# A change to a kernel

A Trainium2 kernel in raw Bass. Each change is traced through the code before it is run; then its result is given, and at the end why.

## The inputs

From the reference program:

~~~python
D_MODEL = 1024
BATCH = 1
SEQ = 2048
DEPTH = 1
CONV_WIDTH = 1024
CONV_KERNEL = 31
N_HEADS = 8
QK_NOPE_DIM = 128
QK_ROPE_DIM = 64
V_DIM = 128
Q_LORA_RANK = 256
KV_LORA_RANK = 256
ATTN_WIDTH = N_HEADS * V_DIM
ROPE_THETA = 10000.0
Q_BLOCK = 128
EPS = 1e-6
IN_SIZES = (
    CONV_WIDTH,
    CONV_WIDTH,
    CONV_WIDTH,
    Q_LORA_RANK,
    KV_LORA_RANK,
    QK_ROPE_DIM,
    ATTN_WIDTH,
    D_MODEL,
    D_MODEL,
)
IN_COLS = 3 * CONV_WIDTH + Q_LORA_RANK + KV_LORA_RANK + QK_ROPE_DIM + ATTN_WIDTH + 2 * D_MODEL
kernel_name = 'hybrid_conformer_mla_block'
_drawn_inputs = setup_inputs
def setup_inputs(seed: int = 0) -> dict:
    key = jax.random.key(seed)
    ks = jax.random.split(key, 24)
    f32 = jnp.float32
    def nrm(k, shape, fan_in, mult=1.0):
        return jax.random.normal(k, shape, f32) * (mult * fan_in ** -0.5)
    def gain(k, shape):
        return 1.0 + 0.02 * jax.random.normal(k, shape, f32)
    x = jax.random.normal(ks[0], (BATCH, SEQ, D_MODEL), f32)
    c = jax.random.normal(ks[1], (BATCH, D_MODEL), f32)
    offsets = jax.random.randint(ks[2], (BATCH, 1), 0, 2048, jnp.int32)
    positions = (offsets + jnp.arange(SEQ, dtype=jnp.int32)[None, :]).astype(jnp.int32)
    return {
        'x': x,
        'c': c,
        'positions': positions,
        'w_ada': nrm(ks[3], (DEPTH, D_MODEL, 3 * D_MODEL), D_MODEL, 0.5),
        'b_ada': 0.02 * jax.random.normal(ks[4], (DEPTH, 3 * D_MODEL), f32),
        'norm_w': gain(ks[5], (DEPTH, D_MODEL)),
        'w_in': nrm(ks[6], (DEPTH, D_MODEL, IN_COLS), D_MODEL),
        'conv_w': nrm(ks[7], (DEPTH, CONV_KERNEL, CONV_WIDTH), CONV_KERNEL),
        'conv_b': 0.02 * jax.random.normal(ks[8], (DEPTH, CONV_WIDTH), f32),
        'conv_ln_w': gain(ks[9], (DEPTH, CONV_WIDTH)),
        'conv_ln_b': 0.02 * jax.random.normal(ks[10], (DEPTH, CONV_WIDTH), f32),
        'w_conv_out': nrm(ks[11], (DEPTH, CONV_WIDTH, D_MODEL), CONV_WIDTH),
        'q_norm_w': gain(ks[12], (DEPTH, Q_LORA_RANK)),
        'w_uq': nrm(ks[13], (DEPTH, Q_LORA_RANK, N_HEADS * (QK_NOPE_DIM + QK_ROPE_DIM)), Q_LORA_RANK),
        'kv_norm_w': gain(ks[14], (DEPTH, KV_LORA_RANK)),
        'w_ukv': nrm(ks[15], (DEPTH, KV_LORA_RANK, N_HEADS * (QK_NOPE_DIM + V_DIM)), KV_LORA_RANK),
        'w_attn_out': nrm(ks[16], (DEPTH, ATTN_WIDTH, D_MODEL), ATTN_WIDTH),
        'w_out': nrm(ks[17], (DEPTH, D_MODEL, D_MODEL), D_MODEL),
        'final_norm_w': gain(ks[18], (D_MODEL,)),
    }
def setup_inputs(seed=0):
    import zlib
    import numpy as np
    out = dict(_drawn_inputs(seed))
    spreads = {}
    factors = {'b_ada': 8.0,
     'norm_w': 8.0,
     'conv_b': 28.959,
     'conv_ln_w': 39.264,
     'conv_ln_b': 39.882,
     'q_norm_w': 8.0,
     'w_uq': 5.661,
     'kv_norm_w': 8.0,
     'final_norm_w': 8.573}
    for name, (base, spread) in spreads.items():
        noise = np.random.default_rng([zlib.crc32(name.encode()), seed]).standard_normal(out[name].shape)
        drawn = base * np.exp(spread * noise) if base else spread * noise
        out[name] = __import__('jax').numpy.asarray(drawn.astype(out[name].dtype))
    for name, factor in factors.items():
        out[name] = (out[name] * factor).astype(out[name].dtype)
    return out
~~~

## The kernel

This version passes the check below. Parts that the changes do not touch are left out, as marked.

~~~python
from contextlib import ExitStack
import concourse.bass as bass
from concourse import mybir
ALU = mybir.AluOpType
ACT = mybir.ActivationFunctionType
AX = mybir.AxisListType
F32 = mybir.dt.float32
F32R = mybir.dt.float32r
BF16 = mybir.dt.bfloat16
I32 = mybir.dt.int32
P = 128
D = 1024
KT = D // P
S = 2048
TC = 512
NC_ = S // TC
TAPS = 31
H = 8
NOPE, ROPE, VD = 128, 64, 128
LAT = 256
LT = LAT // P
CONVW = 1024
C_VAL, C_GLU, C_AGATE = 0, CONVW, 2 * CONVW
C_CQ = 3 * CONVW
C_CKV = C_CQ + LAT
C_KPE = C_CKV + LAT
C_BGATE = C_KPE + ROPE
C_GA = C_BGATE + D
C_GB = C_GA + D
QH = NOPE + ROPE
KVH = NOPE + VD
EPS = 1e-6
NEG = -1e30
R_C, R_NORM, R_BADA, R_CONVB, R_LNW, R_LNB, R_QN, R_KVN, R_END = 0, 8, 16, 40, 48, 56, 64, 66, 68
def split3(pe, out, wh, wl, xh, xl, first, last):
    pe.matmul(out, wh, xh, start=first, stop=False)
    pe.matmul(out, wh, xl, start=False, stop=False)
    return pe.matmul(out, wl, xh, start=False, stop=last)
class Kernel:
    def __init__(self, nc, ctx, ins, out):
        self.nc, self.out = nc, out
        self.x, self.c, self.positions, self.freqs = ins["x"], ins["c"], ins["positions"], ins["freqs"]
        self.w_ada, self.b_ada, self.norm_w, self.w_in = ins["w_ada"], ins["b_ada"], ins["norm_w"], ins["w_in"]
        self.conv_w, self.conv_b = ins["conv_w"], ins["conv_b"]
        self.conv_ln_w, self.conv_ln_b = ins["conv_ln_w"], ins["conv_ln_b"]
        self.q_norm_w, self.kv_norm_w, self.w_uq, self.w_ukv = (
            ins["q_norm_w"], ins["kv_norm_w"], ins["w_uq"], ins["w_ukv"])
        self.w_conv_out, self.w_attn_out, self.w_out = ins["w_conv_out"], ins["w_attn_out"], ins["w_out"]
        self.final_norm_w = ins["final_norm_w"]
        dram = lambda n, s, d: nc.dram_tensor(n, s, d).ap()
        self.gate_dram = dram("gate_dram", [P, D], F32)
        self.ckv_dram = dram("ckv_dram", [2, P, LT, S], F32)
        self.kr_dram = dram("kr_dram", [2, ROPE, S], F32)
        self.trig_dram = dram("trig_dram", [P, S], F32)
        self.agate_dram = dram("agate_dram", [D, S], F32)
        self.bgate_dram = dram("bgate_dram", [D, S], F32)
        self.ga_dram = dram("ga_dram", [D, S], F32)
        self.gb_dram = dram("gb_dram", [D, S], F32)
        self.conv_dram = dram("conv_dram", [D, S], F32)
        self.qlat_dram = dram("qlat_dram", [NC_, P, 2, LT, TC], F32)
        self.v_dram = dram("v_dram", [H * P, S // P, VD], F32)
        self.attn_dram = dram("attn_dram", [D, S], F32)
        self.yb_dram = dram("yb_dram", [D, S], F32)
        self.merged_dram = dram("merged_dram", [D, S], F32)
        sb = lambda n, s, d: ctx.enter_context(nc.sbuf_tensor(n, s, d))
        self.ident = sb("ident", [P, P], F32)
        self.ident16 = sb("ident16", [P, P], BF16)
        self.mask = sb("mask", [P, P], BF16)
        self.mean_mat = sb("mean_mat", [P, P], F32)
        self.eps = sb("eps", [P, 1], F32)
        self.prm_t = sb("prm_t", [P, R_END], F32)
        self.taps_t = sb("taps_t", [P, KT * TAPS], F32)
        self.cact = sb("cact", [P, KT], F32)
def setup_phase(k):
    nc = k.nc
# ... lines 76 to 81 stand in the diff
        sb = lambda n, s, d: ctx.enter_context(nc.sbuf_tensor(n, s, d))
        sem = lambda n: ctx.enter_context(nc.semaphore(n))
        prm = sb("prm", [R_END, P], F32)
        taps_buf = sb("taps", [P, D], F32)
        taps = taps_buf[0:TAPS, :]
        sq = taps_buf[:, 0:D // 2].bitcast(BF16)
        wada = [sb(f"wada{i}", [P, KT, WCOLS], F32) for i in range(W_SLOTS)]
        xs = [sb(f"xs{i}", [P, D], F32) for i in range(X_SLOTS)]
        ss = sb("ss", [P, TT], F32)
        full = [sb(f"full{i}", [P, TC], F32) for i in range(FULLS)]
        acc = [sb(f"ada_acc{i}", [P, 2, WCOLS], F32) for i in range(2)]
        shift = sb("shift", [P, KT], F32)
        gain = sb("gain", [P, KT], F32)
        ps_par = ctx.enter_context(nc.psum_tensor("ps_par", [P, 512], F32))
        ps_ada = ctx.enter_context(nc.psum_tensor("ps_ada", [P, 2 * KT], F32))
        ps_x = ctx.enter_context(nc.psum_tensor("ps_x", [P, BANKS, TC], F32))
        by_last = [wada[n % W_SLOTS] for n in range(PIECES - W_SLOTS, PIECES)]
        halves = [w[:, h * KT // 2:(h + 1) * KT // 2, :].rearrange("p t n -> p (t n)") for w in by_last for h in range(2)]
        x_at = [x[:] for x in xs] + halves
# ... lines 101 to 111 stand in the diff
        ada_mm = sem("ada_mm")
        ada_step = sem("ada_step")
        ada_vec = sem("ada_vec")
        sums_done = sem("sums_done")
        root_done = sem("root_done")
        rstd_done = sem("rstd_done")
        x_scaled = sem("x_scaled")
        x_turned = sem("x_turned")
        full_done = sem("full_done")
        hi_done = sem("hi_done")
        lo_done = sem("lo_done")
        rows = [(R_C, KT, k.c), (R_NORM, KT, k.norm_w), (R_BADA, 3 * KT, k.b_ada), (R_CONVB, KT, k.conv_b),
                (R_LNW, KT, k.conv_ln_w), (R_LNB, KT, k.conv_ln_b), (R_QN, LT, k.q_norm_w), (R_KVN, LT, k.kv_norm_w)]
        w_ada = k.w_ada.rearrange("o (t p) n -> p (o t) n", p=P)
        w_in = k.w_in.rearrange("o (t p) n -> p (o t) n", p=P)
        x_rows = k.x.rearrange("o (i p) d -> (o i) p d", p=P)
        with nc.Block() as block:
            @block.sync
            def _(sp):
                def ada(n):
                    if n >= W_SLOTS:
                        sp.wait_ge(ada_step, KT * (n - W_SLOTS + 1))
                    sp.dma_start(wada[n % W_SLOTS][:], w_ada[:, :, n * WCOLS:(n + 1) * WCOLS]).then_inc(
                        wada_in[n % W_SLOTS], 16)
                def load_x(i):
                    if i >= REUSED:
                        sp.wait_ge(x_turned, KT * ((i - REUSED) // QB + 1))
# ... lines 139 to 149 stand in the diff
                    ada(n)
                for i in range(QB, X_SLOTS):
                    load_x(i)
                for i in range(2):
                    sp.dma_start(k.raw[i][:], w_in[:, :, C_CQ + i * P:C_CQ + (i + 1) * P]).then_inc(first_in, 16)
                for i in range(X_SLOTS, TT):
                    load_x(i)
                sp.wait_ge(first_in, 32)
            @block.gpsimd
            def _(pool):
                pool.memset(k.ident[:], 0.0).then_inc(consts, 1)
                pool.memset(k.mask[:], 0.0).then_inc(consts, 1)
                pool.memset(k.mean_mat[:], 1.0 / D).then_inc(consts, 1)
                pool.memset(k.eps[:], EPS).then_inc(consts, 1)
                pool.wait_ge(consts, 4)
                pool.affine_select(out=k.ident[:], in_=k.ident[:], compare_op=ALU.not_equal, fill=1.0, base=0,
                                   pattern=[[-1, P]], channel_multiplier=1).then_inc(consts, 1)
                pool.affine_select(out=k.mask[:], in_=k.mask[:], compare_op=ALU.is_ge, fill=NEG, base=0,
                                   pattern=[[-1, P]], channel_multiplier=1).then_inc(consts, 1)
                pool.wait_ge(consts, 6)
                pool.tensor_copy(k.ident16[:], k.ident[:]).then_inc(consts, 1)
                for i in range(TT):
                    pool.wait_ge(rstd_done, i // QB + 1)
                    pool.tensor_scalar(x_at[i], x_at[i], ss[:, i:i + 1], 1.0,
# ... lines 174 to 181 stand in the diff
                        if i:
                            act.wait_ge(sums_done, i)
                        act.activation(sq, x_at[i], ACT.Square,
                                       accum_out=ss[:, i:i + 1]).then_inc(sums_done, 1)
                    s = ss[:, g * QB:(g + 1) * QB]
                    act.wait_ge(sums_done, (g + 1) * QB)
                    act.activation(s, s, ACT.Sqrt, scale=1.0 / D, bias=k.eps[:]).then_inc(root_done, 1)
                act.wait_ge(consts, 4)
                roots(0)
                act.wait_ge(ada_vec, 4)
                for g in range(NC_):
                    for t in range(KT):
                        n = g * KT + t
                        act.wait_ge(x_turned, n + 1)
                        if n >= FULLS:
                            act.wait_ge(lo_done, n - FULLS + 1)
                        act.activation(full[n % FULLS][:], ps_x[:, n % BANKS, :], ACT.Identity,
                                       scale=gain[:, t:t + 1], bias=shift[:, t:t + 1]).then_inc(full_done, 1)
                        if (g, t) in ROOTS_AT:
# ... lines 201 to 209 stand in the diff
                    dve.reciprocal(s, s).then_inc(rstd_done, 1)
                dve.wait_ge(cact_done, 1)
                for n in range(PIECES):
                    dve.wait_ge(wada_in[n % W_SLOTS], 16 * (n // W_SLOTS + 1))
                    if n >= 2:
                        dve.wait_ge(ada_mm, n - 1)
                    for t in range(KT):
                        a, w = acc[n % 2][:, t % 2, :], wada[n % W_SLOTS][:, t, :]
                        if t < 2:
                            ins = dve.tensor_scalar(a, w, k.cact[:, t:t + 1], None, ALU.mult)
                        else:
# ... lines 221 to 228 stand in the diff
                dve.scalar_tensor_tensor(gain[:], ps_ada[:, KT:2 * KT], float(D),
                                         k.prm_t[:, R_BADA + KT:R_BADA + 2 * KT], ALU.mult, ALU.add).then_inc(ada_vec, 1)
                dve.wait_ge(ada_vec, 2)
                dve.tensor_scalar_add(gain[:], gain[:], 1.0).then_inc(ada_vec, 1)
                dve.wait_ge(ada_vec, 3)
                dve.tensor_tensor(gain[:], gain[:], k.prm_t[:, R_NORM:R_NORM + KT], ALU.mult).then_inc(ada_vec, 1)
                for g in range(NC_):
                    for t in range(KT):
                        n = g * KT + t
                        hi, lo = (a[:, t, g * TC:(g + 1) * TC] for a in (k.h_hi, k.h_lo))
                        dve.wait_ge(full_done, n + 1)
                        dve.tensor_copy(hi, full[n % FULLS][:]).then_inc(hi_done, 1)
                        dve.wait_ge(hi_done, n + 1)
                        dve.tensor_tensor(lo, full[n % FULLS][:], hi.bitcast(F32), ALU.subtract).then_inc(lo_done, 1)
                        if (g, t) in ROOTS_AT:
                            invert(ROOTS_AT[g, t])
# ... lines 245 to 256 stand in the diff
                        j = n * (WCOLS // P) + m
                        for h in range(2):
# ... lines 259 to 264 stand in the diff
                        n = g * KT + t
                        if n >= BANKS:
                            pe.wait_ge(full_done, n - BANKS + 1)
                        for j in range(QB):
                            mm = pe.transpose(ps_x[:, n % BANKS, j * P:(j + 1) * P],
                                              x_at[g * QB + j][:, t * P:(t + 1) * P], k.ident[:])
                        mm.then_inc(x_turned, 1)
def projection_phase(k):
    nc = k.nc
    PRE = 5
    PER = 6
    KINDS = ["glu", "val", "ga", "gb", "agate", "bgate"]
    COLS = {"glu": C_GLU, "val": C_VAL, "ga": C_GA, "gb": C_GB, "agate": C_AGATE, "bgate": C_BGATE}
    OUTS = {"ga": k.ga_dram, "gb": k.gb_dram, "agate": k.agate_dram, "bgate": k.bgate_dram}
    FUNC = {"glu": ACT.Sigmoid, "val": ACT.Copy, "ga": ACT.Sigmoid, "gb": ACT.Sigmoid,
            "agate": ACT.Silu, "bgate": ACT.Silu}
    PAD = TAPS - 1
    TWO_PI = 6.283185307179586
    C1 = 6.28125
    C2 = float(round((TWO_PI - C1) * 2.0 ** 20) / 2.0 ** 20)
    C3 = TWO_PI - C1 - C2
    MAGIC = 1.5 * 2.0 ** 23
    PI_BELOW = 3.1415925
    NORM = (R_QN, R_KVN)
    GCOLS = 128
    LAT_TILES = 2 * LT
    N_ANGLE = 9
    KPE_HALF = 2 * TC
    with ExitStack() as ctx:
        sb = lambda n, s, d: ctx.enter_context(nc.sbuf_tensor(n, s, d))
        sem = lambda n: ctx.enter_context(nc.semaphore(n))
        raw = k.raw
        wada0 = sb("wada_gate", [P, KT, GCOLS], F32)
        w_hi = [sb(f"w_hi{i}", [P, KT, P], F32R) for i in range(2)]
        w_lo = [sb(f"w_lo{i}", [P, KT, P], F32R) for i in range(2)]
        u = sb("u", [P, PAD + S], F32)
        acc = sb("acc", [P, S], F32)
        sg = sb("sg", [P, S], F32)
        lat = sb("lat", [P, LT, S], F32)
        stage = lat[:, LT - 1, :].rearrange("p (c n) -> p c n", c=NC_)
        part_hi = sb("part_hi", [P, LT, TC], F32R)
        part_lo = sb("part_lo", [P, LT, TC], F32R)
        freqs = sb("freqs", [P, 2], F32)
        halfpi = sb("halfpi", [P, 1], F32)
        ang, turns = u[:, PAD:], sg[:]
        kpe = lat[:, LT - 1, :]
        sq = acc[:].rearrange("p (i t n) -> p i t n", i=2, t=LT)
        wada = [wada0, ang[:, 0:KT * GCOLS].rearrange("p (t n) -> p t n", t=KT)]
        gate_row, ada_acc = sg[:, 0:D], [sg[:, D + i * P:D + (i + 1) * P] for i in range(2)]
        ps = ctx.enter_context(nc.psum_tensor("ps_proj", [P, 2 * NC_, TC], F32))
        raw_in = [sem(f"raw_in{i}") for i in range(2)]
        hi_made = sem("w_hi_made")
        lo_made = sem("w_lo_made")
        chunk_mm = sem("chunk_mm")
        chunk_out = sem("chunk_out")
        stored = sem("stored")
        glu_used = sem("glu_used")
        conv_tap = sem("conv_tap")
        conv_done = sem("conv_done")
        conv_out = sem("conv_out")
        pos_in = sem("pos_in")
        filled = sem("filled")
        angle_step = sem("angle_step")
        trig_done = sem("trig_done")
        trig_out = sem("trig_out")
        squared = sem("squared")
        summed = sem("summed")
        mean_mm = sem("mean_mm")
        rooted = sem("rooted")
        inverted = sem("inverted")
        scaled = sem("lat_scaled")
        part_hi_done, part_lo_done = sem("part_hi_done"), sem("part_lo_done")
        part_hi_out, part_lo_out = sem("part_hi_out"), sem("part_lo_out")
        kpe_step = sem("kpe_step")
        wada_in = [sem(f"wada_gate_in{i}") for i in range(2)]
        trig_back = sem("trig_back")
        gate_mm = sem("gate_mm")
        gate_read = sem("gate_read")
        gate_out = sem("gate_out")
        ada_step = sem("ada_gate_step")
# ... lines 345 to 348 left out
        def tile_weights(sp, slot, col, step=0, swap=False):
            if swap:
                for to, at, n in ((0, 0, ROPE), (ROPE, ROPE // 2, ROPE // 2), (ROPE + ROPE // 2, 0, ROPE // 2)):
                    sp.dma_start(raw[slot][:, :, to:to + n], w_in[:, :, C_KPE + at:C_KPE + at + n]).then_inc(raw_in[slot], 16)
            else:
                sp.dma_start(raw[slot][:], w_in[:, :, col:min(col + D + P, k.w_in.shape[2])][:, :, bass.ds(step, P)]).then_inc(raw_in[slot], 16)
# ... lines 355 to 357 left out
        with nc.Block() as block:
            @block.sync
            def _(sp):
# ... lines 361 to 368 left out
                for t in range(PRE):
# ... lines 370 to 378 left out
                    if t == 2 * LT:
                        sp.wait_ge(gate_read, D // GCOLS)
# ... lines 381 to 415 left out
            def _(act):
                def split_hi(t_count, slot, raw_need, used):
# ... lines 418 to 420 left out
                    act.activation(w_hi[slot][:], raw[slot][:], ACT.Copy).then_inc(hi_made, 1)
# ... lines 422 to 428 left out
                def square(n):
# ... lines 430 to 432 left out
                    act.activation(sq[:, n % 2], lat[:, :, c * TC:(c + 1) * TC], ACT.Square).then_inc(squared, 1)
                def root(n):
                    act.wait_ge(mean_mm, n + 1)
                    act.activation(sq[:, n % 2, 1, :], ps[:, NC_ + n % NC_, :], ACT.Sqrt, scale=D / LAT,
# ... lines 437 to 494 left out
            def _(pool):
# ... lines 496 to 499 left out
                def split_lo(n_made, slot):
                    pool.wait_ge(hi_made, n_made)
                    pool.tensor_tensor(w_lo[slot][:], raw[slot][:], w_hi[slot][:].bitcast(F32),
                                       ALU.subtract).then_inc(lo_made, 1)
                def gate_piece(n):
# ... lines 505 to 508 left out
                    pool.dma_start(wada[n % 2][:], w_ada[:, :, 2 * D + n * GCOLS:2 * D + (n + 1) * GCOLS]).then_inc(
# ... lines 510 to 521 left out
                for t in range(PRE):
# ... lines 523 to 526 left out
                    if t + 1 in GATE_TILES:
                        n = 4 * GATE_TILES.index(t + 1)
                        for n in range(n + 2, min(n + 6, D // GCOLS)):
# ... lines 530 to 537 left out
            def _(dve):
# ... lines 539 to 553 left out
                def sum_squares(n):
                    dve.wait_ge(squared, n + 1)
                    dve.tensor_tensor(sq[:, n % 2, 0, :], sq[:, n % 2, 0, :], sq[:, n % 2, 1, :],
                                      ALU.add).then_inc(summed, 1)
                def normalise(n):
                    a, c = divmod(n, NC_)
                    root = sq[:, n % 2, 1, :]
# ... lines 561 to 564 left out
                    for t in range(LT):
                        ins = dve.scalar_tensor_tensor(x[:, t, :], x[:, t, :], k.prm_t[:, NORM[a] + t:NORM[a] + t + 1],
                                                       root, ALU.mult, ALU.mult)
                    ins.then_inc(scaled, 1)
                def gate_read_out(n):
                    dve.wait_ge(gate_mm, n + 1)
                    dve.tensor_scalar(gate_row[:, n * P:(n + 1) * P], ps[:, n % NC_, 0:GCOLS], float(D), None,
                                      ALU.mult).then_inc(gate_read, 1)
                def gate_pieces(ns):
                    for n in ns:
# ... lines 575 to 577 left out
                        dve.tensor_scalar(ada_acc[n % 2], k.ident[:], k.prm_t[:, b:b + 1], None,
# ... lines 579 to 581 left out
                        for t in range(KT):
                            if t or n:
                                dve.wait_ge(ada_step, KT * n + t)
                            dve.scalar_tensor_tensor(ada_acc[n % 2], wada[n % 2][:, t, :], k.cact[:, t:t + 1], ada_acc[n % 2],
# ... lines 586 to 613 left out
                with dve.Fori(0, H) as i:
                    dve.wait_ge(glu_used, i + 2)
                    dve.wait_ge(conv_out, i * 16 + 16)
                    tap = lambda n: k.taps_t[:, bass.ds(i * TAPS + n, 1)]
                    dve.tensor_scalar(acc[:], u[:, 0:S], tap(0), k.prm_t[:, bass.ds(i + R_CONVB, 1)],
                                      ALU.mult, ALU.add).then_inc(conv_tap, 1)
                    for n in range(1, TAPS):
                        dve.wait_ge(conv_tap, i * (TAPS - 1) + n)
                        ins = dve.scalar_tensor_tensor(acc[:], u[:, n:n + S], tap(n), acc[:],
                                                       ALU.mult, ALU.add)
                        ins.then_inc(conv_tap if n < TAPS - 1 else conv_done, 1)
            @block.tensor
            def _(pe):
                def tile(slot, lo_need, free_need, means=None, roots=None, gates_before=0, gates_from=None):
                    pe.wait_ge(lo_made, lo_need)
                    for c in range(NC_):
                        if means is not None:
                            for n in ((0, 1) if c == 0 else (c + 1,) if c + 1 < NC_ else ()):
                                pe.wait_ge(summed, means + n + 1)
                                pe.wait_ge(chunk_out, means // NC_ * LT * NC_ + LT * NC_)
                                pe.matmul(ps[:, NC_ + n, :], k.mean_mat[:], sq[:, (means + n) % 2, 0, :],
# ... lines 635 to 642 left out
                        for t in range(KT):
                            mm = split3(pe, out, w_hi[slot][:, t, :], w_lo[slot][:, t, :],
                                        k.h_hi[:, t, c * TC:(c + 1) * TC], k.h_lo[:, t, c * TC:(c + 1) * TC],
                                        t == 0, t == KT - 1)
                        mm.then_inc(chunk_mm, 1)
# ... lines 648 to 661 left out
def value_phase(k):
    nc = k.nc
    V_BANKS = 8
    SLOTS = 3
    QB = TC // P
    HALVES = H * VD // TC
    HH = TC // VD
    TT = S // P
    with ExitStack() as ctx:
        sb = lambda n, s, d: ctx.enter_context(nc.sbuf_tensor(n, s, d))
        sem = lambda n: ctx.enter_context(nc.semaphore(n))
        raw = [sb(f"wv_raw{i}", [P, LT, TC], F32) for i in range(HALVES)]
# ... lines 674 to 676 left out
        ps = ctx.enter_context(nc.psum_tensor("ps_v", [P, V_BANKS, TC], F32))
# ... lines 678 to 694 left out
        with nc.Block() as block:
            @block.sync
            def _(sp):
# ... lines 698 to 701 left out
                for half in range(HALVES):
                    for t in range(LT):
                        sp.dma_start(raw[half][:, t, :].rearrange("p (h n) -> p h n", n=VD),
# ... lines 705 to 709 left out
                def load(to, src):
                    sp.dma_start(to, src).then_inc(next_in, 16)
                    return 1
                v_rows = k.v_dram.rearrange("(h p) j n -> j p h n", p=P)
                for j in range(TT):
# ... lines 715 to 718 left out
                    if j == 0:
                        for to, src in first_weights(k):
                            sp.dma_start(to, src).then_inc(head_in, 16)
# ... lines 722 to 733 left out
            def _(pe):
                for j in range(TT):
                    if j % QB == 0:
                        pe.wait_ge(ckv_in[j // QB], 32)
                    for half in range(HALVES):
# ... lines 739 to 744 left out
                        for t in range(LT):
                            mm = split3(pe, ps[:, m % V_BANKS, :], k.ckv_hi[:, t, q], k.ckv_lo[:, t, q],
                                        w_hi[half][:, t, :], w_lo[half][:, t, :], t == 0, t == LT - 1)
                        mm.then_inc(v_mm, 1)
            @block.scalar
            def _(act):
                for half in range(HALVES):
                    act.wait_ge(raw_in[half], 16 * LT)
                    act.activation(w_hi[half][:], raw[half][:], ACT.Copy).then_inc(w_hi_made, 1)
                copy_half(act, lambda to, src: act.activation(to, src, ACT.Copy), 0)
# ... lines 755 to 757 left out
            def _(dve):
                for half in range(HALVES):
                    dve.wait_ge(w_hi_made, half + 1)
                    dve.tensor_tensor(w_lo[half][:], raw[half][:], w_hi[half][:].bitcast(F32),
                                      ALU.subtract).then_inc(w_lo_made, 1)
                copy_half(dve, lambda to, src: dve.tensor_copy(to, src), 1)
# ... lines 764 to 773 left out
def attention_phase(k):
# ... lines 775 to 853 left out
    with ExitStack() as ctx:
        sb = lambda n, s, d: ctx.enter_context(nc.sbuf_tensor(n, s, d))
        sem = lambda n: ctx.enter_context(nc.semaphore(n))
        qlat, raw, wh, wl = k.qlat, k.head_raw, k.wh, k.wl
# ... lines 858 to 872 left out
        ps = ctx.enter_context(nc.psum_tensor("ps_ring", [P, RING, TC], F32))
        ps_t = ctx.enter_context(nc.psum_tensor("ps_t", [P, 2, TC], F32))
# ... lines 875 to 929 left out
        with nc.Block() as block:
            @block.sync
            def _(sp):
                sp.sem_inc(o_out, O_OUT_CREDIT)
                def weights(q_cols, kv_cols):
                    sp.dma_start(raw[:, :, 0:QH], w_uq[:, :, bass.ds(q_cols, QH)]).then_inc(raw_in, 16)
                    sp.dma_start(raw[:, :, QH:QH + HALF],
                                 w_uq[:, :, NOPE + HALF:][:, :, bass.ds(q_cols, HALF)]).then_inc(raw_in, 16)
                    sp.dma_start(raw[:, :, QH + HALF:QH + ROPE],
                                 w_uq[:, :, NOPE:][:, :, bass.ds(q_cols, HALF)]).then_inc(raw_in, 16)
                    sp.dma_start(raw[:, :, 2 * P:3 * P], w_ukv[:, :, bass.ds(kv_cols, NOPE)]).then_inc(raw_in, 16)
                def values(rows, c):
                    sp.dma_start(v_raw[c % 2][:], k.v_dram[:, c * QB:(c + 1) * QB][bass.ds(rows, P)]).then_inc(
# ... lines 943 to 945 left out
                def gate(rows, g, n):
                    sp.wait_ge(o_out, n * 16 + O_OUT_CREDIT)
                    sp.sem_inc(passed, 1)
                    sp.dma_start(bg[:], k.bgate_dram[:, g * TC:(g + 1) * TC][bass.ds(rows, P), :]).then_inc(bg_in, 16)
                def store(rows, g, n):
                    sp.wait_ge(o_done, n + 1 + O_CREDIT)
                    sp.dma_start(k.attn_dram[:, g * TC:(g + 1) * TC][bass.ds(rows, P), :], bg[:]).then_inc(o_out, 16)
# ... lines 953 to 960 left out
                def head(i, last):
                    rows = sp.snap(i * P) if not last else i * P
                    for c in (2, 3):
                        sp.wait_ge(v_lo_made, At(i).values(c - 2) + 1)
                        sp.sem_inc(passed, 1)
                        values(rows, c)
# ... lines 967 to 974 left out
                    for n, g in enumerate(ORDER):
                        gate(rows, g, i * QB + n)
# ... lines 977 to 984 left out
                        store(rows, g, i * QB + n)
# ... lines 986 to 990 left out
            def _(pe):
# ... lines 992 to 997 left out
                def project(e, at, n, prol):
# ... lines 999 to 1008 left out
                    if kind in ("QN", "QR"):
                        if kind == "QN":
                            pe.wait_ge(qlat_in[c % 2], (c // 2 + 1) * 16 if prol else at.i * 32 + (32 + (c // 2 + 1) * 16))
                        for t in range(LT):
                            mm = split3(pe, bank, wh[:, t, w], wl[:, t, w], qlat[c % 2][:, 0, t, :],
                                        qlat[c % 2][:, 1, t, :], t == 0, t == LT - 1)
                    else:
                        s = slice(c * TC, (c + 1) * TC)
                        for t in range(LT):
                            mm = split3(pe, bank, wh[:, t, w], wl[:, t, w], k.ckv_hi[:, t, s], k.ckv_lo[:, t, s],
                                        t == 0, t == LT - 1)
                    mm.then_inc(proj_mm, 1)
                def scores(at, s):
# ... lines 1022 to 1029 left out
                    for c in range(g + 1):
# ... lines 1031 to 1039 left out
                        mm = pe.matmul(out, qr[0:ROPE, q], k.kr_lo[:, ks], start=False, stop=(c < g))
                        if c == g:
                            mm = pe.matmul(out[:, b * P:(b + 1) * P], k.ident16[:], k.mask[:], start=False, stop=True)
                        mm.then_inc(scores_mm, 1)
                def turn(at, n):
# ... lines 1045 to 1050 left out
                    for b in range(r, QB):
                        x = (p_at(g, b) + j) * P
                        mm = pe.transpose(ps_t[:, n % 2, b * P:(b + 1) * P], prob[:, x:x + P], k.ident[:])
                    mm.then_inc(t_done, 1)
# ... lines 1055 to 1086 left out
            def _(act):
                def run(ev, at, prol=False):
                    number = order_of(ev)
                    for kind, n in ev:
                        if kind == "W":
                            act.wait_ge(raw_in, at.i * (16 * N_RAW) + 32 * N_RAW)
                            act.wait_ge(proj_mm, at.i * N_PROJ + N_PROJ)
                            act.activation(wh[:], raw[:], ACT.Copy).then_inc(w_hi_made, 1)
# ... lines 1095 to 1138 left out
            def _(dve):
                dve.sem_inc(t_lo, LO_CREDIT)
                dve.sem_inc(o_done, O_CREDIT)
                def run(ev, at, prol=False):
                    number = order_of(ev)
                    for kind, n in ev:
# ... lines 1145 to 1190 left out
                        elif kind == "E":
                            g, b = BLOCKS[n]
                            dve.wait_ge(exp_done, at.scores(chunk_no[n, g] + 1))
                            if g:
# ... lines 1195 to 1197 left out
                                src = rinv[:, n:n + 1]
                            else:
                                src = rsum[:, n, 0:1]
                            dve.reciprocal(rinv[:, n:n + 1], src).then_inc(rinv_done, 1)
# ... lines 1202 to 1219 left out
            def _(pool):
# ... lines 1221 to 1224 left out
                def run(ev, at, prol=False):
                    for kind, n in ev:
                        if kind == "W":
                            pool.wait_ge(w_hi_made, at.i + 2)
                            pool.tensor_tensor(wl[:], raw[:], wh[:].bitcast(F32), ALU.subtract).then_inc(w_lo_made, 1)
# ... lines 1230 to 1248 left out
def output_phase(k):
    nc = k.nc
    N = NC_
    BANKS = 6
# ... lines 1253 to 1267 left out
    with ExitStack() as ctx:
        sb = lambda n, s, d: ctx.enter_context(nc.sbuf_tensor(n, s, d))
        sem = lambda n: ctx.enter_context(nc.semaphore(n))
        raw = [sb(f"o_raw{i}", [P, KT, P], F32) for i in range(2)]
        w_hi, w_lo = sb("o_w_hi", [P, KT, D], F32R), sb("o_w_lo", [P, KT, D], F32R)
# ... lines 1273 to 1282 left out
        ps = ctx.enter_context(nc.psum_tensor("o_ps", [P, BANKS, TC], F32))
        ps_m = ctx.enter_context(nc.psum_tensor("o_ps_m", [P, 2, TC], F32))
        gate_row, norm_row = (r[:].rearrange("p t n -> p (t n)") for r in raw)
        x = [ag[:, 2 * i:2 * i + 2, :].rearrange("p t n -> p (t n)") for i in range(XS)]
        res = [z[:, 2 * i:2 * i + 2, :].rearrange("p t n -> p (t n)") for i in range(XS)]
        rstd, sq = tot, tot[:].bitcast(BF16)
# ... lines 1289 to 1325 left out
        with nc.Block() as block:
            @block.sync
            def _(sp):
                def piece(w, m):
# ... lines 1330 to 1332 left out
                    sp.dma_start(raw[m % 2][:], weights[w][:, :, cols(m)]).then_inc(raw_in[m % 2], 16)
# ... lines 1334 to 1339 left out
                def gates(u):
# ... lines 1341 to 1345 left out
                    rows, s = slice(m * P, (m + 1) * P), chunk(n % N)
                    sp.dma_start(g[u % SL][:], (k.gb_dram if n < N else k.ga_dram)[rows, s]).then_inc(g_in[u % SL], 16)
                    if n >= N:
                        o = u - U_CONV
                        sp.wait_ge(y_out[o % SL], 16 * (o // SL + 1))
                        sp.dma_start(yb[u % SL][:], k.yb_dram[rows, s]).then_inc(g_in[u % SL], 16)
# ... lines 1352 to 1400 left out
                sp.dma_start(norm_row, k.final_norm_w.rearrange("(o d) -> o d", o=1).to_broadcast([P, D])).then_inc(
# ... lines 1402 to 1417 left out
            def _(pe):
# ... lines 1419 to 1424 left out
                for u in range(U_END):
# ... lines 1426 to 1430 left out
                    for t in range(KT):
                        if m == 0:
                            pe.wait_ge(lo_done, n * KT + t + 1)
                        mm = split3(pe, ps[:, u % BANKS, :], w_hi[:, t, cols(m)], w_lo[:, t, cols(m)],
# ... lines 1435 to 1437 left out
                    mm.then_inc(tile_mm, 1)
                for f, (i, half) in enumerate(FINAL):
# ... lines 1440 to 1445 left out
                    for t in range(KT):
                        if i % PER == 0 and half == 0:
                            pe.wait_ge(lo_done, n * KT + t + 1)
                        mm = split3(pe, ps[:, u % BANKS, :], a_hi[n % 2][:, t, q], a_lo[n % 2][:, t, q],
                                    w_hi[:, t, s], w_lo[:, t, s], t == 0, t == KT - 1)
                    mm.then_inc(tile_mm, 1)
            @block.scalar
            def _(act):
                def weight_hi(w, m):
# ... lines 1455 to 1458 left out
                    act.activation(w_hi[:, :, cols(m)], raw[m % 2][:], ACT.Copy).then_inc(hi_made, 1)
                def operand_hi(c, t, src):
                    if c >= 2 and t == 0:
                        act.wait_ge(tile_mm, KT * (c - 1))
                    act.activation(a_hi[c % 2][:, t, :], src[:, t, :], ACT.Copy).then_inc(hi_done, 1)
# ... lines 1464 to 1467 left out
                def conv_operand(c):
# ... lines 1469 to 1477 left out
                    for t in range(KT):
                        act.wait_ge(scaled, 2 * j + t // HALF + 1)
                        act.activation(z[:, t, :], v[:, t, :], ACT.Silu, scale=k.prm_t[:, R_LNW + t:R_LNW + t + 1],
                                       bias=k.prm_t[:, R_LNB + t:R_LNB + t + 1]).then_inc(silu_done, 1)
# ... lines 1482 to 1496 left out
                for i in range(TT):
# ... lines 1498 to 1503 left out
                    act.activation(sq, res[i % XS], ACT.Square, accum_out=ss[:, i:i + 1]).then_inc(row_squared, 1)
                    act.wait_ge(row_squared, i + 1)
                    act.activation(ss[:, i:i + 1], ss[:, i:i + 1], ACT.Sqrt, scale=1.0 / D,
                                   bias=k.eps[:]).then_inc(row_rooted, 1)
            @block.gpsimd
            def _(pool):
                def weight_lo(w, m):
                    pool.wait_ge(hi_made, w * KT + m + 1)
                    pool.tensor_tensor(w_lo[:, :, cols(m)], raw[m % 2][:], w_hi[:, :, cols(m)].bitcast(F32),
# ... lines 1513 to 1538 left out
            def _(dve):
                wide = lambda ap: ap.unsqueeze(1).to_broadcast([P, HALF, TC])
                def total(j, which, src):
# ... lines 1542 to 1545 left out
                    dve.tensor_reduce(tot[:], src[:].rearrange("p t s -> p s t"), AX.X, ALU.add).then_inc(summed, 1)
                def operand_lo(c, ts):
                    src = z if is_conv(c) else v
                    for t in ts:
                        dve.wait_ge(hi_done, c * KT + t + 1)
                        dve.tensor_tensor(a_lo[c % 2][:, t, :], src[:, t, :], a_hi[c % 2][:, t, :].bitcast(F32),
# ... lines 1552 to 1612 left out
def build(nc, ins, out, phases=PHASES):
    with ExitStack() as ctx:
        k = Kernel(nc, ctx, ins, out)
        with ExitStack() as hctx:
            k.h_hi = hctx.enter_context(nc.sbuf_tensor("h_hi", [P, KT, S], F32R))
            k.h_lo = hctx.enter_context(nc.sbuf_tensor("h_lo", [P, KT, S], F32R))
            k.raw = [hctx.enter_context(nc.sbuf_tensor(f"raw{i}", [P, KT, P], F32)) for i in range(2)]
# ... lines 1620 to 1623 left out
        with ExitStack() as actx:
            k.ckv_hi = actx.enter_context(nc.sbuf_tensor("ckv_hi", [P, LT, S], F32R))
            k.ckv_lo = actx.enter_context(nc.sbuf_tensor("ckv_lo", [P, LT, S], F32R))
            k.kr_hi2 = actx.enter_context(nc.sbuf_tensor("kr_hi2", [P, S], F32R))
            k.kr_lo = actx.enter_context(nc.sbuf_tensor("kr_lo", [ROPE, S], F32R))
            k.trig = actx.enter_context(nc.sbuf_tensor("trig", [P, S], F32))
            k.qlat = [actx.enter_context(nc.sbuf_tensor(f"qlat{i}", [P, 2, LT, TC], F32R)) for i in range(2)]
            k.head_raw = actx.enter_context(nc.sbuf_tensor("head_raw", [P, LT, 3 * P], F32))
            k.wh = actx.enter_context(nc.sbuf_tensor("head_w_h", [P, LT, 3 * P], F32R))
            k.wl = actx.enter_context(nc.sbuf_tensor("head_w_l", [P, LT, 3 * P], F32R))
# ... lines 1634 to 1639 left out
_INS = ["x", "c", "positions", "w_ada", "b_ada", "norm_w", "w_in", "conv_w", "conv_b", "conv_ln_w", "conv_ln_b",
# ... lines 1641 to 1646 left out
def kernel(**inputs):
# ... lines 1648 to 1659 left out
    out = nc.dram_tensor("out_0_dram", (1, S, D), _mybir.dt.float32, kind="ExternalOutput").ap()
# ... lines 1661 to 1663 left out
~~~

## The check

Each version is built for the chip and then run in the instruction-level simulator with its race detector on. The run must end, and the outputs must be finite and agree with the reference within bounds. A version can fail by a data race, a semaphore race, a deadlock, NaN or inf, wrong values, a read of memory that it has not written, or a refusal by the build. The simulator fills memory that was never written with NaN and refuses most reads of bytes that still belong to an earlier tile. The race detector takes semaphore waits and drains, with what follows from them, as order. Queue order serves between TensorE's matmuls and transposes, except in the row-tile case below; on another engine it does not order a compute instruction's write after an earlier compute instruction's read, whatever the distance. It also counts as data races, when nothing orders them, two engines on one PSUM bank and 32-partition quadrant, reads included; two matmuls from different row tiles of one tiling mode into one bank and quadrant; and two Pool instructions in which different Q7 cores both read or both write the same 16 partitions, the cores being counted from each operand's start partition. A wait on an engine's compute instruction covers its earlier compute instructions. Most reads of SBUF or PSUM bytes last written under another tensor's name are refused, padding included.

## Change 1, to the kernel above

~~~diff
--- before.py
+++ after.py
@@ -76,6 +76,7 @@
     WCOLS = 256
     W_SLOTS, X_SLOTS, BANKS, FULLS = 4, 6, 6, 2
     PIECES = 2 * D // WCOLS
+    PARAMS_AT, C_COL = 3, 448
     QB = TC // P
     TT = S // P
     with ExitStack() as ctx:
@@ -101,11 +102,13 @@
         x_at += x_at[:TT - len(x_at)]
         ROOTS_AT = {(0, 1): 1, (0, 5): 2, (1, 3): 3}
         OWN, REUSED = X_SLOTS, X_SLOTS + len(halves)
+        c_in = sem("c_in")
         params_in = sem("params_in")
         wada_in = [sem(f"wada_in{i}") for i in range(W_SLOTS)]
         x_in = [sem(f"x_in{g}") for g in range(NC_)]
         first_in = sem("first_in")
         consts = sem("consts")
+        c_turned = sem("c_turned")
         params_t = sem("params_t")
         params_sb = sem("params_sb")
         cact_done = sem("cact_done")
@@ -139,11 +142,14 @@
                     elif i >= OWN:
                         sp.wait_ge(ada_step, KT * (PIECES - W_SLOTS + 1 + (i - OWN) // 2))
                     sp.dma_start(x_at[i], x_rows[i]).then_inc(x_in[i // QB], 16)
-                for r, n, src in rows:
-                    sp.dma_start(prm[r:r + n, :], src.rearrange("o (t p) -> (o t) p", p=P)).then_inc(params_in, 16)
-                sp.dma_start(taps, k.conv_w.rearrange("o t c -> (o t) c")).then_inc(params_in, 16)
+                def row(r, n, src, landed):
+                    sp.dma_start(prm[r:r + n, :], src.rearrange("o (t p) -> (o t) p", p=P)).then_inc(landed, 16)
+                row(*rows[0], c_in)
                 for n in range(W_SLOTS):
                     ada(n)
+                for r in rows[1:]:
+                    row(*r, params_in)
+                sp.dma_start(taps, k.conv_w.rearrange("o t c -> (o t) c")).then_inc(params_in, 16)
                 for i in range(QB):
                     load_x(i)
                 for n in range(W_SLOTS, PIECES):
@@ -174,8 +180,8 @@
                                        ALU.mult, ALU.mult).then_inc(x_scaled, 1)
             @block.scalar
             def _(act):
-                act.wait_ge(params_sb, 1)
-                act.activation(k.cact[:], k.prm_t[:, R_C:R_C + KT], ACT.Silu).then_inc(cact_done, 1)
+                act.wait_ge(c_turned, 1)
+                act.activation(k.cact[:], ps_par[:, C_COL:C_COL + KT], ACT.Silu).then_inc(cact_done, 1)
                 def roots(g):
                     act.wait_ge(x_in[g], 16 * QB)
                     for i in range(g * QB, (g + 1) * QB):
@@ -201,9 +207,6 @@
                             roots(ROOTS_AT[g, t])
             @block.vector
             def _(dve):
-                dve.wait_ge(params_t, 2)
-                dve.tensor_copy(k.prm_t[:], ps_par[:, 0:R_END]).then_inc(params_sb, 1)
-                dve.tensor_copy(k.taps_t[:], ps_par[:, P:P + KT * TAPS]).then_inc(params_sb, 1)
                 def invert(g):
                     s = ss[:, g * QB:(g + 1) * QB]
                     dve.wait_ge(root_done, g + 1)
@@ -221,8 +224,13 @@
                             dve.wait_ge(ada_step, KT * n + t - 1)
                             ins = dve.scalar_tensor_tensor(a, w, k.cact[:, t:t + 1], a, ALU.mult, ALU.add)
                         ins.then_inc(ada_step, 1)
+                    if n == PARAMS_AT + 1:
+                        dve.wait_ge(params_t, 2)
+                        dve.tensor_copy(k.prm_t[:], ps_par[:, 0:R_END]).then_inc(params_sb, 1)
+                        dve.tensor_copy(k.taps_t[:], ps_par[:, P:P + KT * TAPS]).then_inc(params_sb, 1)
                     if n == PIECES - 3:
                         invert(0)
+                dve.wait_ge(params_sb, 2)
                 dve.wait_ge(ada_mm, PIECES)
                 dve.scalar_tensor_tensor(shift[:], ps_ada[:, 0:KT], float(D), k.prm_t[:, R_BADA:R_BADA + KT],
                                          ALU.mult, ALU.add).then_inc(ada_vec, 1)
@@ -245,12 +253,16 @@
             @block.tensor
             def _(pe):
                 pe.wait_ge(consts, 6)
-                pe.wait_ge(params_in, 16 * (len(rows) + 1))
-                pe.transpose(ps_par[:, 0:R_END], prm[:], k.ident[0:R_END, 0:R_END]).then_inc(params_t, 1)
-                for t in range(KT):
-                    mm = pe.transpose(ps_par[:, P + t * TAPS:P + (t + 1) * TAPS], taps[:, t * P:(t + 1) * P],
-                                      k.ident[0:TAPS, 0:TAPS])
-                mm.then_inc(params_t, 1)
+                pe.wait_ge(c_in, 16)
+                pe.transpose(ps_par[:, C_COL:C_COL + KT], prm[R_C:R_C + KT, :],
+                             k.ident[0:KT, 0:KT]).then_inc(c_turned, 1)
+                def params():
+                    pe.wait_ge(params_in, 16 * len(rows))
+                    pe.transpose(ps_par[:, 0:R_END], prm[:], k.ident[0:R_END, 0:R_END]).then_inc(params_t, 1)
+                    for t in range(KT):
+                        mm = pe.transpose(ps_par[:, P + t * TAPS:P + (t + 1) * TAPS], taps[:, t * P:(t + 1) * P],
+                                          k.ident[0:TAPS, 0:TAPS])
+                    mm.then_inc(params_t, 1)
                 for n in range(PIECES):
                     pe.wait_ge(ada_step, KT * (n + 1))
                     for m in range(WCOLS // P):
@@ -259,6 +271,8 @@
                             mm = pe.matmul(ps_ada[:, j:j + 1], acc[n % 2][:, h, m * P:(m + 1) * P],
                                            k.mean_mat[:, 0:1], start=(h == 0), stop=(h == 1))
                     mm.then_inc(ada_mm, 1)
+                    if n == PARAMS_AT:
+                        params()
                 for g in range(NC_):
                     pe.wait_ge(x_scaled, QB * (g + 1))
                     for t in range(KT):
~~~

### Trace

1. The diff, hunk by hunk.
   - Constants `PARAMS_AT, C_COL = 3, 448`.
   - New semaphores `c_in` and `c_turned`.
   - SP queue: row 0 (c) now signals `c_in` and goes first. The four `ada` loads follow, then rows 1 to 7 and `taps` on `params_in`, then `load_x(0..3)`.
   - ACT: the head wait changes from `params_sb` 1 to `c_turned` 1, and Silu reads `ps_par[:, 448:456]`.
   - DVE: the two copies out of `ps_par` leave the head of the queue.
   - DVE: the copies reappear after piece n = 4, with a `params_sb` 2 wait after the loop.
   - PE: an early transpose of the c rows alone, with the rest moved into `params()`.
   - PE: `params()` is called after piece n = 3.

2. Semaphore counts. `rows` has 8 entries, so `params_in` receives 7 row loads plus `taps`, 8 × 16 = 128. The PE wait is `16 * len(rows)` = 128, the whole total, so no partial count can satisfy it. `c_in` has one load and a wait of 16. `params_t` reaches 2 and `params_sb` reaches 2. These agree.

3. The c path. `prm[R_C:R_C + KT, :]` is rows 0 to 7, [8, 128], landed under `c_in`. The output is [128, 8] fp32 with an 8 × 8 identity, and `consts` 6 covers the identity. Columns 448 to 455 avoid parameters 0 to 67 and taps 128 to 375. ScalarE may read PSUM, and Silu writes `cact` in SBUF. The later transpose of all 68 rows rereads rows 0 to 7, which the earlier `c_in` wait on the same queue covers. Operands are legal.

4. `ps_par` is [128, 512] fp32, exactly one 2 KiB bank. Can the ACT read of columns 448 to 455 meet the PE writes of `params()`? The Trainium skill's PSUM page says two engines on one bank and quadrant collide even at different columns. PE calls `params()` only after `pe.wait_ge(ada_step, KT * (n + 1))` with n = 3, that is 32. DVE produces those steps after `dve.wait_ge(cact_done, 1)`, which the ACT read itself increments. The read is finished first, so that bank is safe. DVE then reads the bank after `params_t` 2, and PE writes nothing more there.

5. Is there a cycle between DVE and PE? At n = 0 and 1 DVE needs no `ada_mm`; at n = 4 it needs 3 and gets it from pieces 0 to 2. After its piece 4, DVE waits `params_t` 2. PE reaches `params()` after `ada_step` 32, with `params_in` depending only on unconditional SP loads. DVE continues at n = 5 with `ada_mm` 4, posted before `params()`. At n = 7 it needs `ada_mm` 6, posted after pieces 4 and 5. SP's `ada(4)` needs `ada_step` 8, and its four opening loads need nothing. No cycle appears.

6. `prm_t` readers. `shift` and `gain` in this phase come after `dve.wait_ge(params_sb, 2)`. The visible users of `taps_t` stand in later blocks. Closed.

7. The removed ACT wait. `act.wait_ge(params_sb, 1)` followed the DVE copy, which followed `params_t` 2, which followed the transposes reading `prm` and `taps`. So ACT formerly did nothing before the taps had been read. What did that guard besides `prm_t`? The allocation is `taps_buf = sb("taps", [P, D], F32)`, with `taps = taps_buf[0:TAPS, :]` and `sq = taps_buf[:, 0:D // 2].bitcast(BF16)`. `sq` therefore covers bytes 0 to 2047 of every partition, and `taps` covers bytes 0 to 4095 of partitions 0 to 30. The overlap is 2048 bytes on 31 partitions, channels 0 to 511 of every tap.

8. First write into `sq`. After Silu, ACT does `act.wait_ge(consts, 4)` and `roots(0)`. That waits `x_in[0]` 64 and then issues `act.activation(sq, x_at[i], ACT.Square, ...)` with i = 0, where `if i` adds no wait. Squares 1 to 3 wait only on `sums_done`, posted by ACT. Does `x_in[0]` imply that the taps have been read? `load_x(0)` to `load_x(3)` have i < `OWN` = 6, so neither wait in `load_x` applies. SP issues them directly after the `taps` load, with no dependence on PE. `x_in[0]` says nothing about `params_t`.

9. The other side. PE reads `taps[:, t * P:(t + 1) * P]`, t = 0 to 7, in `params()` after `ada_step` 32. For t = 0 to 3 these are columns 0 to 511, exactly under `sq`. No ACT wait before `roots(0)` is raised after that: `c_turned` precedes the PE piece loop and `consts` comes from Pool. DVE reaches `invert(0)` only after piece 5, but that is a consumer of ACT's roots and does not hold ACT back. The Square writes and the PE reads have no order in either direction.

10. The `taps` DMA itself. Does its write have an order with the Square write? Both are loads from SP; the skill's DMA page says two DMAs on one engine or queue are not ordered in completion. ACT never waits `params_in`, but it waits `x_in[0]` 64, on four later 128-partition loads from the same queue; these use all 16 DMA engines, and each engine's increment lands only after its earlier writes, so the ACT write into `sq` follows the DMA write into `taps`. The same tensor name owns both views, so the name rule is not the complaint.

11. Weighing. The counts, the PSUM bank and the progress of the queues hold. The certain fault is missing order on `taps_buf`: ACT's Square against PE's transposes. It exists on every schedule, whatever timing chance gives. Wrong convolution weights would also follow, but the detector should meet the unordered accesses first. The forecast is a data race.

Verdict before the run: it fails with a data race (chance of passing: 3 in 100).

### Result

The version failed with a data race.

~~~text
RaceCondition: Single-core race (core 0)
WRITE(taps) without proper synchronization with prior op READ(taps) which is PE instruction #19, but this WRITE is only synchronized with PE instructions through #1.
Prior Instruction I-595 :  PE Matmult out=[dt.float32@ps_par_set+128:[[512, 128], [1, 31]]] in=[dt.float32@ident_set:[[128, 31], [1, 31]], dt.float32@taps_set:[[1024, 31], [1, 128]]] start_tensor_calc=True stop_tensor_calc=True is_transpose=True tile_size=(32, 128) tile_position=(0, 0) 
Current Instruction I-155 : ACT Activation wait:S[x_in0]>=64 out=[dt.bfloat16@taps_set:[[2048, 128], [1, 1024]], dt.float32@ss_set:[[16, 128], [1, 1]]] in=[dt.float32@xs0_set:[[1024, 128], [1, 1024]], 0, 1, 0] func=ActivationFunctionType.Square  update:S[sums_done]++1
~~~

## Trying a fix

Steps 7 to 9 found this: the `Square` waiting only `x_in0` >= 64 writes `taps_set`, which PE #19, I-595, reads as the first taps transpose; ACT is ordered only through PE #1, via `c_turned`. ACT must wait `params_t` 2 before `roots(0)`, which also covers step 10's DMA.

~~~diff
--- before.py
+++ after.py
@@ -194,4 +194,5 @@
                     act.activation(s, s, ACT.Sqrt, scale=1.0 / D, bias=k.eps[:]).then_inc(root_done, 1)
                 act.wait_ge(consts, 4)
+                act.wait_ge(params_t, 2)
                 roots(0)
                 act.wait_ge(ada_vec, 4)
~~~

`params_t` 2 comes after the last taps transpose, and PE waited `params_in` 128 first, so both the reads and the load precede the squares. The new risk is a cycle: PE reaches `params()` with `ada_step` 32, which needs only `cact_done`, already posted, and DVE wants roots first at n = 5. No cycle appears, and no space is added. Silu still runs early. A hidden second fault in left-out lines is the remaining doubt. Chance of passing: 92 in 100.

The patched version passed the check.

The run confirms that the added wait orders the squares after the tap reads and the `taps` load; the patched version was not run on a chip. It cures the fault and keeps the early Silu, but gives up overlapping the first squares with pieces 0 to 3. `ada_step` 32 does not need "only `cact_done`": it also needs `wada_in` loads and `ada_mm` 2.

## Why change 1 failed

A write to scratch that aliases another buffer must be ordered either before that buffer's load or after its last read; here it was ordered neither way. Before the change `act.wait_ge(params_sb, 1)` put the squares after that read through DVE's copy and its wait on `params_t` 2; `c_turned` covers only the rows of c. A chip could be harmed too: the Trainium skill's overview says engines run in parallel and synchronize only through semaphores, so squares could replace taps before PE reads them.

The trace in hindsight. The forecast was right. Steps 7 to 9 decided it, and the message confirms step 9's pair.

Step 9's clause "no order in either direction" holds for the four Squares of `roots(0)`, which the step is about; the message reports the first. The Squares of `roots(1)` to `roots(3)` go through the same `sq`, but ACT issues them after `act.wait_ge(ada_vec, 4)`, which DVE posts after `params_sb` 2, so they do follow PE's reads.

Step 10's pair, the taps DMA against the Square, is ordered in the code: ACT waits on no `params_in`, but its wait for `x_in[0]` 64 covers the earlier load on the same queue. The message does not name it. In the patched version the added wait orders it too, since PE waits `params_in` 128 before it posts `params_t`.

On step 4's bank question, the patched version, with those lines unchanged, ran clean in the simulator. No deciding step rests on left-out lines.

To carry over. When a change replaces an engine's early wait with a narrower one, list every buffer that the old wait protected through its chain, including scratch that aliases another buffer, and check that each later write on that engine is still ordered against that buffer's load and reads.
